# A change to a kernel

A Trainium2 kernel in raw Bass. Each change is traced through the code before it is run; then its result is given, and at the end why.

## The inputs

From the reference program:

~~~python
D_MODEL = 1024
BATCH = 1
SEQ = 256
DEPTH = 2
N_META = 16
D_ATTN = D_MODEL // 2
D_RNN = D_MODEL - D_ATTN
N_HEADS = 8
QK_NOPE = 64
QK_ROPE = 32
QK_HEAD = QK_NOPE + QK_ROPE
V_HEAD = D_ATTN // N_HEADS
Q_LORA = 384
KV_LORA = 256
ROPE_BASE = 10000.0
N_RNN_BLOCKS = 8
RNN_BLOCK = D_RNN // N_RNN_BLOCKS
CONV_W = 4
LRU_C = 8.0
D_FF = 2816
N_EXPERTS = 8
TOP_K = 2
D_FF_EXPERT = 1408
Q_BLOCK = 128
EPS = 1e-6
N_DENSE = (DEPTH + 1) // 2
N_MOE = DEPTH // 2
SPLITS = (Q_LORA, Q_LORA + KV_LORA, Q_LORA + KV_LORA + QK_ROPE, Q_LORA + KV_LORA + QK_ROPE + D_RNN)
D_IN = Q_LORA + KV_LORA + QK_ROPE + 2 * D_RNN
kernel_name = "hymba_mla_rglru_moe_trunk"
~~~

The reference program's inputs, by name, type and shape:

~~~text
x: float32 [1, 256, 1024]
positions: int32 [1, 256]
meta_tokens: float32 [16, 1024]
norm_mix_g: float32 [2, 1024]
w_in: float32 [2, 1024, 1696]
q_norm_g: float32 [2, 384]
w_uq: float32 [2, 384, 768]
kv_norm_g: float32 [2, 256]
w_ukv: float32 [2, 256, 1024]
q_head_g: float32 [2, 96]
k_head_g: float32 [2, 96]
conv_w: float32 [2, 4, 512]
conv_b: float32 [2, 512]
w_a: float32 [2, 8, 64, 64]
b_a: float32 [2, 512]
w_i: float32 [2, 8, 64, 64]
b_i: float32 [2, 512]
lru_lambda: float32 [2, 512]
attn_out_g: float32 [2, 512]
rnn_out_g: float32 [2, 512]
w_out: float32 [2, 1024, 1024]
norm_ffn_g: float32 [2, 1024]
ffn_w_gate: float32 [1, 1024, 2816]
ffn_w_up: float32 [1, 1024, 2816]
ffn_w_down: float32 [1, 2816, 1024]
router_w: float32 [1, 1024, 8]
moe_w_gate: float32 [1, 8, 1024, 1408]
moe_w_up: float32 [1, 8, 1024, 1408]
moe_w_down: float32 [1, 8, 1408, 1024]
~~~

## The kernel

This version passes the check below. Parts that the changes do not touch are left out, as marked.

~~~python
import concourse.bass as bass
from concourse import mybir
from concourse.alu_op_type import AluOpType as ALU
from contextlib import ExitStack, contextmanager
import numpy as np
F32 = mybir.dt.float32
F32R = mybir.dt.float32r
I32 = mybir.dt.int32
U32 = mybir.dt.uint32
ACT = mybir.ActivationFunctionType
AX = mybir.AxisListType
P = 128
# ... lines 13 to 16 left out
DEPTH = 2
DH2 = D // 2
CH = DH2 // P
NH, NOPE, ROPE = 8, 64, 32
# ... lines 21 to 23 left out
QC, KVC = QL // P, KVL // P
D_IN = QL + KVL + ROPE + 2 * DH2
CONV = 4
FF = 2816
FC = FF // P
NE, FE = 8, 1408
# ... lines 30 to 34 left out
SPL = 4
# ... lines 36 to 51 left out
C_LAST = C_TOK + 2
# ... lines 53 to 102 left out
class Block:
    def __init__(self, bank, order, before, per_order=0, per_before=0):
        self.bank, self.order, self.before = bank, order, before
        self.per_order, self.per_before = per_order, per_before
    def ready(self, i=0):
        return self.order + 1 + self.per_order * i
    def emptied(self, i=0):
        return self.before + self.per_before * i
class Plan:
    def __init__(self):
        self.order, self.before, self.blocks, self.turn = 0, [0] * 8, {}, 0
    def add(self, name, bank=None):
        if bank is None:
            bank, self.turn = self.turn % 4, self.turn + 1
        self.blocks[name] = Block(bank, self.order, self.before[bank])
        self.order += 1
        self.before[bank] += 1
    def loop(self, name, banks, times):
        per = [banks.count(b) for b in range(8)]
        for j, b in enumerate(banks):
# ... lines 123 to 128 left out
        self.eng, self.sem, self.base, self.n = eng, sem, 0, 0
# ... lines 130 to 144 left out
XR0 = QL + KVL + ROPE
W_IN_COLS = [(0, QL), (QL, KVL + ROPE), (XR0, GC), (XR0 + GC, GC), (XR0 + DH2, GC), (XR0 + DH2 + GC, GC)]
CHUNK_OF_IN = [0, 1, 2, 3, 6, 7]
UQ, UKV, WO = 4, 5, 8
W_IN_PIECES = [(0, m * P, P) for m in range(QC)] + [(1, 0, P), (1, P, P), (1, KVL + ROPE - QKH, QKH)]
W_IN_PIECES += [(j, m * P, P) for j in range(2, 6) for m in range(2)]
IN_BLOCKS = [("q", c) for c in range(QC)] + [("kv", 0), ("kv", 1), ("kr", 0)]
IN_BLOCKS += [("xr", c) for c in range(CH)] + [("gt", c) for c in range(CH)]
NB = len(IN_BLOCKS)
N_IN = NB - QC + PARTS
ATTENTION = [[("gt", 1), ("scores", 0), ("scores", 1), ("scores", 2), ("gt", 2), ("gt", 3), ("meta", 0),
              ("values", 0), ("values", 1), ("values", 2)],
             [("gt", 1), ("scores", 1), ("scores", 2), ("gt", 2), ("gt", 3), ("values", 1), ("values", 2)]]
OUT_BANK = (7, 4, 5)
VAR_AT = 8
AHEAD = 2
WARM = 5
P_BANK = (6, 7, 2)
GT_BANK = ((6, 5, 4, 7), (6, 5, 4, 5))
N_FF = 2 * (FF // GC) + KD
MIX0 = [0, PER_MIX + N_FF]
# ... lines 166 to 171 stand in the diff
        def add(*name, bank=None):
            pl.add((l, *name), bank)
        for k, (n, c) in enumerate(IN_BLOCKS[:NB - CH]):
            add(n, c, bank={("kv", 1): 6, ("kr", 0): 7}.get((n, c)))
            if k == QC - 1:
                add("n1part", bank=4)
            if k == QC:
                add("n1ss", bank=4)
            if (n, c) == ("xr", 1):
                add("latss", bank=4)
            if (n, c) == ("xr", 3):
# ... lines 183 to 197 stand in the diff
        for j in range(2):
            add("kn", j)
        add("v", 0, bank=6)
        for j in range(2, NH // 2):
            add("kn", j)
        add("qkss", bank=4)
        add("v", 1, bank=5)
        add("v", 2, bank=7)
# ... lines 206 to 208 left out
        for what, t in ATTENTION[l]:
            if what == "scores":
                for h in range(NH if t else 1):
                    add("s", t, h, bank=None if t else 6)
            elif what == "gt":
                add("gt", t, bank=GT_BANK[l][t])
            elif what == "meta":
                add("p", t, META, bank=6)
            elif what == "values":
                if t:
                    for i, h in enumerate(items(t)):
# ... lines 220 to 234 left out
        if l == 0:
            for j, b in enumerate((0, 1, 2, 3)):
# ... lines 237 to 274 left out
def build(nc, ins, out):
    pl = plan_blocks()
    B = pl.blocks
    positions = ins["positions"]
    with ExitStack() as ctx:
        def sem(name):
            return ctx.enter_context(nc.semaphore(name))
        def sb(name, shape, dt=F32, to=ctx):
            return to.enter_context(nc.sbuf_tensor(name, shape, dt))
        ps = ctx.enter_context(nc.psum_tensor("ps", [P, 8, 512], F32))
# ... lines 285 to 290 left out
        u32 = sb("u32", [P, KD, T])
# ... lines 292 to 305 left out
        gdiag = sb("gdiag", [P, 2, CH, P])
        hba = sb("hba", [P, DEPTH * CH])
        hbi = sb("hbi", [P, DEPTH * CH])
# ... lines 309 to 320 left out
        xr = sb("xr", [P, CH, T + CONV - 1], to=mixer)
        gt = sb("gt", [P, CH, T], to=mixer)
        xc = sb("xc", [P, CH, T], to=mixer)
        ta = sb("ta", [P, CH, T], to=mixer)
        tb = sb("tb", [P, CH, T], to=mixer)
        kr = sb("kr", [P, 3, T], to=mixer)
        qT = sb("qT", [P, NH, T], to=mixer)
        kT = sb("kT", [P, NH, T], to=mixer)
        vt = sb("vt", [P, 3, DH2], to=mixer)
        other = ExitStack()
        ksq = sb("ksq", [P, NH, T], to=other)
# ... lines 332 to 390 left out
        filled = sem("filled")
        emptied = [sem(f"emptied{b}") for b in range(8)]
# ... lines 393 to 418 left out
        lat_done = sem("lat_done")
        krg_done = sem("krg_done")
        krsq_done = sem("krsq_done")
        xc_done = sem("xc_done")
        ti_done = sem("ti_done")
# ... lines 424 to 439 left out
        n2_filled = sem("n2_filled")
        n2_part = sem("n2_part")
        n2_root = sem("n2_root")
        n1_root = sem("n1_root")
        rn_power = sem("rn_power")
        qscale_done = sem("qscale_done")
        sc_done = sem("sc_done")
        exp_done = sem("exp_done")
# ... lines 448 to 453 stand in the diff
        sgff = sem("sgff")
        aff_done = sem("aff_done")
        ahi_done = sem("ahi_done")
        alo_done = sem("alo_done")
        angle = sem("angle")
        sine = sem("sine")
        splus = sem("splus")
        splus_e = sem("splus_e")
# ... lines 462 to 489 left out
        def col(name, l, k=0, rows=slice(0, P)):
            first, per = ROWS[name]
            n = first + l * per + k
            return vec[rows, n:n + 1]
        def fill(eng, b, i=0):
            if b.before or b.per_before:
                if isinstance(b.emptied(i), int) and b.emptied(i) == 0:
                    return
                eng.wait_ge(emptied[b.bank], b.emptied(i))
        def bank(b, rows=slice(0, P), cols=slice(0, T)):
            return ps[rows, b.bank, cols]
# ... lines 501 to 512 left out
        def later(k):
            return [PARTS + 3] if k == 0 else [k + SPL + 1] if k >= QC else []
# ... lines 515 to 552 left out
        def matmul3(pe, dst, w, xs, start, stop, swap=False):
# ... lines 554 to 564 left out
        def _(sp):
# ... lines 566 to 570 left out
            def mixer_loads(l):
                pieces = {0: 4, 1: 7, 2: 9, 3: 11, 6: 13, 7: 15, 8: 17, 9: 19, 10: 21, 11: 23}
                for j in range(PER_MIX):
# ... lines 574 to 601 left out
                    if j == 3:
                        if l:
                            sp.wait_ge(filled, B[0, "wi", CH - 1].ready())
# ... lines 605 to 634 left out
            def expert_loads(done):
                with sp.Fori(0, NE) as e:
                    for j in range(PER_EXPERT):
                        n = MOE0 + j
                        freed(n, need_lo=MOES0 + 2 * (j - RAW + 1) + EP * (e + done))
                        if j < 8:
                            hf, kind, kk = j // 4, j // 2 % 2, j % 2
# ... lines 642 to 659 left out
        def _(pool):
# ... lines 661 to 667 left out
            pool.tensor_scalar(hbi[:, :], vec[:, fi:fi + n], 0.5, None, ALU.mult).then_inc(hba_done, 1)
# ... lines 669 to 720 left out
            for l in range(DEPTH):
                pool.wait_ge(lat_done, 5 * l + 5)
# ... lines 723 to 747 left out
                if l == 0:
                    pool.wait_ge(filled, B[l, "p", 0, META].ready())
# ... lines 750 to 800 left out
        def _(act):
# ... lines 802 to 812 left out
            def split(s, land, src, i=0, chunks=0):
# ... lines 814 to 819 left out
                elif s >= SPL:
# ... lines 821 to 823 left out
                    else:
                        act.wait_ge(filled, piece_used(s - SPL) + 2 * chunks * i)
                act.activation(placed(whi, s, src), src, ACT.Copy).then_inc(hi_done, 1)
            def mix(l, *js):
                for j in js:
                    split(SPLIT0[l] + j, *mix_piece(l, j))
            def ff(c, i=0, chunks=0):
                split(FFS0 + c, *ff_piece(c), i, chunks)
            def take(b, dst, func=ACT.Copy, rows=slice(0, P), cols=slice(0, T), done=None, i=0, **kw):
                act.wait_ge(filled, b.ready(i))
                act.activation(dst, bank(b, rows, cols), func, **kw).then_inc(emptied[b.bank], 1)
            def chunk(phase, c, c0, split_it=True):
                act.wait_ge(h_done, KD * phase + c + 1)
                l, g = divmod(phase, 2)
                if split_it:
                    act.activation(uhi[:, c, c0:T], hT[:, c, c0:T], ACT.Copy,
                                   scale=col(("norm_mix_g", "norm_ffn_g")[g], l, c)).then_inc(uhi_done, 1)
                dst = u32 if split_it else qT
                act.activation(dst[:, c, c0:T], hT[:, c, c0:T], ACT.Square).then_inc(nsq_done, 1)
            def root_all(b, dst, n, done):
                act.wait_ge(filled, b.ready())
                act.activation(dst, bank(b), ACT.Sqrt, bias=eps[:, :], scale=1.0 / n).then_inc(emptied[b.bank], 1)
                act.wait_ge(emptied[b.bank], b.before + 1)
                mark().then_inc(done, 1)
            def root_rows(b, rows):
                act.wait_ge(filled, b.ready())
# ... lines 850 to 853 left out
            def first_high(c):
                act.wait_ge(x_in[c // 2], 16)
                act.activation(uhi[:, c, :], hT[:, c, :], ACT.Copy, scale=col("norm_mix_g", 0, c)).then_inc(uhi_done, 1)
            def first_squares(cs):
                for c in cs:
                    act.activation(u32[:, c, :], hT[:, c, :], ACT.Square).then_inc(nsq_done, 1)
            def tables():
                act.wait_ge(angle, 1)
                act.activation(sinT[:, :], rope[:, 2, :], ACT.Sin).then_inc(sine, 1)
                act.wait_ge(angle, 2)
                act.activation(cosT[:, :], rope[:, 3, :], ACT.Sin).then_inc(sine, 1)
                act.wait_ge(splus, 1)
                act.activation(spt[:, 1, :], spt[:, 0, :], ACT.Exp, scale=-1.0).then_inc(splus_e, 1)
# ... lines 867 to 870 left out
            def tokens_high(hf):
                for t in range(2):
                    b = B["ut", t, hf]
                    act.wait_ge(filled, b.ready())
                    v = slice(t * D + hf * 512, t * D + hf * 512 + 512)
                    act.activation(uhi[:, :, :].rearrange("p k t -> p (k t)")[:, v], ps[:, b.bank, :], ACT.Copy)                       .then_inc(tok_hi, 1)
            act.wait_ge(vec_in, 16)
            for m in range(PARTS):
                first_high(2 * m)
                first_high(2 * m + 1)
                mix(0, m)
            first_squares(range(KD))
            mix(0, PARTS, PARTS + 1, PARTS + 2)
            for l in range(DEPTH):
                c0 = first_token(l)
                if l:
                    mix(l, 0, 1)
                    chunk(2, KD - 2, 0)
                    chunk(2, KD - 1, 0)
                    mix(l, 2, 3, PARTS, PARTS + 1, PARTS + 2)
                take(B[l, "n1part"], rsb[:, :])
                root_all(B[l, "n1ss"], rsb[:, :], ROPE * D, n1_root)
                for k, (name, c) in enumerate(IN_BLOCKS[:NB - CH]):
                    if (name, c) == ("xr", 2):
                        root_rows(B[l, "latss"], 2 * ROPE)
                    if name == "xr" and c == 0:
                        act.wait_ge(cq_raw, 6 * l + 6)
                        act.activation(u32[:, 0:QC, :], cq[:, :, :], ACT.Square).then_inc(squares, 1)
                        act.activation(u32[:, QC:QC + KVC, :], ckv[:, :, :], ACT.Square).then_inc(squares, 1)
                        act.activation(kr[NOPE:QKH, 2, :], kr[NOPE:QKH, 0, :], ACT.Square).then_inc(krsq_done, 1)
                    mix(l, *later(k))
                    if (name, c) == ("xr", 2):
# ... lines 903 to 914 stand in the diff
                        act.wait_ge(filled, b.ready())
# ... lines 916 to 932 stand in the diff
                    for c in range(CH):
                        n = l * CH + c
                        act.activation(xr[:, c, 0:T], ta[:, c, :], ACT.Exp, bias=nsp4[:, n:n + 1], scale=nsp4[:, n:n + 1])
                    mark().then_inc(decay_done, 1)
                    act.wait_ge(decay_done, l + 1)
                def decay_tanh():
                    for c in range(CH):
                        n = l * CH + c
                        act.activation(ta[:, c, :], ta[:, c, :], ACT.Tanh, bias=sp4[:, n:n + 1], scale=sp4[:, n:n + 1])\
                           .then_inc(th_done, 1)
# ... lines 943 to 951 stand in the diff
                act.wait_ge(s_done, l + 1)
                act.activation(ta[:, :, :], ta[:, :, :], ACT.Sqrt, scale=0.25).then_inc(root_done, 1)
                for t in range(3):
                    value_block(t)
                b = B[l, "qrt"]
                act.wait_ge(filled, b.ready())
                for t in range(3):
                    n = TILES[t][1]
                    heads_at = ps[0:n, b.bank, P * t:P * t + P].rearrange("p (g i) -> p g i", i=ROPE)[:, :, 0:2]
                    q = act.activation(rt[0:n, t, :].rearrange("p (g i) -> p g i", i=2), heads_at, ACT.Copy, scale=QKH ** -0.5)
# ... lines 962 to 964 left out
                def gate_square(c):
                    act.wait_ge(gt_done, CH * l + c + 1)
                    act.activation(ta[:, c, :], gt[:, c, :], ACT.Square).then_inc(gsq_done, 1)
                def gate_tanh(c):
                    act.wait_ge(ginner, CH * l + c + 1)
                    act.activation(ta[:, c, :], ta[:, c, :], ACT.Tanh, scale=0.7978845608028654 * 0.044715).then_inc(gtanh, 1)
                def rnn_square(c):
                    act.wait_ge(rnn_done, CH * l + c + 1)
                    act.activation(ta[:, c, :], xc[:, c, :], ACT.Square).then_inc(squares, 1)
                def exponential(t, h):
                    lead, n = TILES[t]
                    keys = lead + n
                    act.activation(scores[t][0:n, h, 0:keys], scores[t][0:n, h, 0:keys], ACT.Exp,
                                   bias=small[0:n, t, 1, h:h + 1], accum_out=small[0:n, t, 2, h:h + 1]).then_inc(exp_done, 1)
                def turned(t, h):
                    b = B[l, "p", t, h]
                    act.wait_ge(filled, b.ready())
                    if h >= 3:
                        act.wait_ge(pv_done, SUMS0[l, t] + h - 2)
                    act.activation(pT[:, h % 3, 0:t * P], ps[:, b.bank, 0:t * P], ACT.Copy).then_inc(emptied[b.bank], 1)
                def out_high(t):
                    lead, n = TILES[t]
                    b = B[l, "ot", t]
                    act.wait_ge(filled, b.ready())
                    turns = ps[:, b.bank, :].rearrange("p (c n) -> p c n", n=P)[:, :, 0:n]
                    act.activation(mx[:, 0, :, lead:lead + n], turns, ACT.Copy).then_inc(mixhi, CH)
                def rn_high(c):
                    act.wait_ge(rnn_done, CH * l + c + 1)
                    act.activation(rnh[:, c, c0:T], xc[:, c, c0:T], ACT.Copy, scale=col("rnn_out_g", l, c)).then_inc(mixhi, 1)
                def exponentials(t, after=None):
                    act.wait_ge(sc_done, len(tiles(0)) * l + tiles(l).index(t) + 1)
# ... lines 996 to 1024 left out
                act.wait_ge(filled, b.ready())
# ... lines 1026 to 1075 left out
                if l == 0:
# ... lines 1077 to 1079 left out
                    act.activation(rsb[:, :], ps[:, 4, 0:T], ACT.Copy).then_inc(n2_part, 1)
                    act.wait_ge(n2_filled, 2)
                    act.activation(rsb[:, :], ps[:, 4, 0:T], ACT.Sqrt, bias=eps[:, :], scale=1.0 / (ROPE * D)).then_inc(n2_root, 1)
                    def tanh_gate(k):
                        act.wait_ge(gs_done, k)
                        act.activation(tff[:, :, :], gsf[:, :, :], ACT.Tanh, scale=0.5).then_inc(sgff, 1)
                    with act.Fori(0, 5) as i:
                        for g in range(2):
# ... lines 1088 to 1094 left out
                            act.activation(ahi[:, bass.ds(4 * i + 2 * g, 2), :], aff[:, :, :], ACT.Copy).then_inc(ahi_done, 1)
# ... lines 1096 to 1101 left out
                    act.activation(ahi[:, 20:22, :], aff[:, :, :], ACT.Copy).then_inc(ahi_done, 1)
# ... lines 1103 to 1111 left out
            def experts(p):
                e0 = NE * p
                base = [XB[b] * NE * p for b in range(2)]
                def tokens(low, i):
                    for b in range(4):
                        act.wait_ge(xg_full, 8 * PAIRS * p + 4 * low + b + 1 + 8 * i)
                        act.activation((xel if low else xeh)[:, 2 * b:2 * b + 2, :, :],
                                       ps[:, b, :].rearrange("p (k h n) -> p k h n", k=2, h=2), ACT.Copy).then_inc(xg_free, 1)
                def result(e, side, early=False):
# ... lines 1121 to 1124 left out
                    act.activation(ysb[:, side, :], ps[:, 4:6, :].rearrange("p b n -> p (b n)"), ACT.Copy,
                                   scale=slotg[:, side, 0:1]).then_inc(y_done, 1)
                def expert(e, half, gathers, more, first=False):
                    n0 = [base[bk] + XB[bk] * e for bk in range(2)]
                    used = W0 + EP * (e + e0)
                    def sigmoid(hf, width):
                        act.wait_ge(w_used, used + 8 * hf + 4)
                        act.wait_ge(slot_done, e + e0 + 1)
                        act.activation(sg[:, 0:2 * width].rearrange("p (b n) -> p b n", b=2), ps[:, 0:2, 0:width],
                                       ACT.Tanh, scale=slotg[:, half, 1:2]).then_inc(sg_done, 1)
                    def turned(k0, bks):
                        for bk, cnt, blk in bks:
                            act.wait_ge(xr_full[bk], n0[bk] + blk)
                            act.activation(heh[:, k0:k0 + cnt, :], ps[:, 6 + bk, 0:cnt * P].rearrange("p (k n) -> p k n", k=cnt),
                                           ACT.Copy).then_inc(xr_hi[bk], 1)
# ... lines 1140 to 1178 left out
                for hf in range(2):
# ... lines 1180 to 1184 left out
                    act.activation(ysb[:, 1, v], ps[:, 4 + hf, :], ACT.Copy, scale=slotg[:, 1, 0:1])                       .then_inc(y_done if hf else half_done, 1)
# ... lines 1186 to 1194 left out
        def _(dve):
            ch = Chain(dve, d_link)
            link = ch.link
            dve.memset(gdiag[:, :, :, :], 0.0).then_inc(zeroed, 1)
# ... lines 1199 to 1212 left out
            def mix(l, *js):
                for j in js:
                    lo(SPLIT0[l] + j, *mix_piece(l, j))
# ... lines 1216 to 1224 left out
            def low_chunk(phase, c, c0):
                l, g = divmod(phase, 2)
                dve.wait_ge(uhi_done, KD * phase + c + 1)
                dve.scalar_tensor_tensor(ulo[:, c, c0:T], hT[:, c, c0:T], col(("norm_mix_g", "norm_ffn_g")[g], l, c),
                                         uhi[:, c, c0:T].bitcast(F32), ALU.mult, ALU.subtract).then_inc(ulo_done, 1)
            dve.wait_ge(vec_in, 16)
            for m in range(PARTS):
                low_chunk(0, 2 * m, 0)
                low_chunk(0, 2 * m + 1, 0)
                mix(0, m)
            for m in range(PARTS):
                dve.wait_ge(x_in[m], 16)
            dve.engine_nop().then_inc(h_done, KD)
            mix(0, PARTS, PARTS + 1, PARTS + 2)
            for l in range(DEPTH):
                c0 = first_token(l)
                if l:
                    mix(l, 2, 3, PARTS, PARTS + 1, PARTS + 2)
# ... lines 1243 to 1245 left out
                def scaled(name, c):
                    b = B[l, name, c]
                    r = slice(NOPE, QKH) if name == "kr" else slice(0, P)
                    dst = {"q": cq[:, c % QC, :], "kv": ckv[:, c % KVC, :], "kr": kr[r, 0, :], "xr": xr[:, c, CONV - 1:],
                           "gt": gt[:, c, :]}[name]
                    dve.wait_ge(filled, b.ready())
                    dve.tensor_tensor(dst, bank(b, r), rsb[r, :], ALU.mult).then_inc(emptied[b.bank], 1)
                    dve.wait_ge(emptied[b.bank], b.before + 1)
                def convolution(c):
                    cw = [vec[:, ROWS["conv_w"][0] + (l * CONV + j) * CH + c:][:, 0:1] for j in range(CONV)]
                    link(dve.tensor_scalar(xc[:, c, :], xr[:, c, 0:T], cw[0], col("conv_b", l, c), ALU.mult, ALU.add))
                    for j in range(1, CONV):
                        q = dve.scalar_tensor_tensor(xc[:, c, :], xr[:, c, j:j + T], cw[j], xc[:, c, :], ALU.mult, ALU.add)
                        if j < CONV - 1:
                            link(q)
                    q.then_inc(xc_done, 1)
                for k, (name, c) in enumerate(IN_BLOCKS[:NB - CH]):
                    if (name, c) == ("xr", 0):
                        link(dve.memset(xr[:, :, 0:CONV - 1], 0.0))
                    scaled(name, c)
                    if name != "xr":
                        dve.engine_nop().then_inc(cq_raw, 1)
                    if (name, c) == ("xr", CH - 1):
                        for bc, lat, g, cs in (("cqbc", cq, "q_norm_g", QC), ("kvbc", ckv, "kv_norm_g", KVC)):
                            b = B[l, bc]
                            dve.wait_ge(filled, b.ready())
                            for m in range(cs):
# ... lines 1273 to 1285 stand in the diff
                def gelu_gate(c):
                    scaled("gt", c)
                    dve.engine_nop().then_inc(gt_done, 1)
                gelu_gate(0)
                mix(l, *(j for k in range(NB - SPL - CH + 1, NB - CH - 1) for j in later(k)))
                dve.wait_ge(ti_done, l + 1)
                dve.wait_ge(xc_done, CH * (l + 1))
                link(dve.scalar_tensor_tensor(tb[:, :, :], tb[:, :, :], 1.0, xc[:, :, :], ALU.add, ALU.mult))
                decay = xr[:, :, 0:T]
# ... lines 1295 to 1298 left out
                dve.wait_ge(filled, b.ready())
                dve.wait_ge(krsq_done, l + 1)
                if not l:
                    dve.wait_ge(sine, 2)
# ... lines 1303 to 1306 left out
                for j in range(2):
                    b = B[l, "rot", j]
                    dve.wait_ge(filled, b.ready())
                    dve.tensor_tensor(ksq[:, 6 + j, :], bank(b), sinT[:, :], ALU.mult).then_inc(emptied[b.bank], 1)
                    link(dve.tensor_tensor(ksq[:, 4 + j, :], ksq[:, 4 + j, :], cosT[:, :], ALU.mult))
                    for i in range(4):
                        g = slice(ROPE * i, ROPE * (i + 1))
                        q = dve.tensor_tensor(qT[r, 4 * j + i, :], ksq[g, 6 + j, :], ksq[g, 4 + j, :], ALU.add)
                    if j == 0:
# ... lines 1316 to 1321 stand in the diff
                dve.tensor_tensor(tb[:, :, :], tb[:, :, :], ta[:, :, :], ALU.mult).then_inc(b_done, 1)
                n = slice(0, NOPE)
                for h in range(0, NH, 2):
                    b, b1 = B[l, "kbc", h], B[l, "kbc", h + 1]
                    assert b1.bank == b.bank + 1
                    dve.wait_ge(filled, b1.ready())
                    if h == 0:
                        dve.wait_ge(ksq_done, l + 1)
                        dve.wait_ge(vec_done, 1)
                    two = slice(b.bank, b.bank + 2)
                    dve.scalar_tensor_tensor(kT[n, h:h + 2, :], kT[n, h:h + 2, :], gqk[n, l:l + 1], ps[n, two, 0:T],
                                             ALU.mult, ALU.mult)
                    both = kr[r, 1:2, :].to_broadcast([ROPE, 2, T])
                    dve.tensor_tensor(kT[r, h:h + 2, :], both, ps[r, two, 0:T], ALU.mult).then_inc(emptied[b1.bank], 1)
                    dve.engine_nop().then_inc(emptied[b.bank], 1)
                dve.wait_ge(b_done, l + 1)
                def scan(*cs):
                    for c in cs:
                        dve.tensor_tensor_scan(xc[:, c, :], decay[:, c, :], tb[:, c, :], 0.0, ALU.mult, ALU.add)
                gelu_gate(1)
                dve.wait_ge(qscale_done, l + 1)
                def meta_maxima():
# ... lines 1344 to 1350 left out
                    dve.wait_ge(filled, b.ready())
# ... lines 1352 to 1356 left out
                def maxima(t):
# ... lines 1358 to 1362 left out
                    for h in range(NH):
                        b = B[l, "s", t, h]
                        dve.wait_ge(filled, b.ready())
                        q = dve.tensor_tensor_reduce(out=scores[t][0:n, h, 0:keys], in0=ps[0:n, b.bank, 0:keys],
                                                     in1=con[0:n, m0:m0 + keys], scale=rt[0:n, t, h:h + 1],
# ... lines 1368 to 1374 left out
                def turned(t, h):
                    b = B[l, "p", t, h]
                    cols = t * P if h < META else TILES[t][1]
                    dve.wait_ge(filled, b.ready())
# ... lines 1379 to 1381 left out
                def averages(t):
                    n = TILES[t][1]
                    o = osb_of(t)
                    dve.wait_ge(exp_done, NH * (len(tiles(0)) * l + tiles(l).index(t) + 1))
# ... lines 1386 to 1389 left out
                    dve.wait_ge(filled, b.ready())
# ... lines 1391 to 1407 left out
                def out_low(t):
                    lead, n = TILES[t]
                    b = B[l, "ot", t]
                    dve.wait_ge(filled, b.ready())
# ... lines 1412 to 1422 left out
                def group_sums():
                    b = B[l, "rnpart"]
                    dve.wait_ge(filled, b.ready())
                    dve.tensor_copy(tb[:, 0, c0:T], bank(b, cols=slice(c0, T))).then_inc(emptied[b.bank], 1)
                def rn_variance():
                    b = B[l, "rnvar"]
                    dve.wait_ge(filled, b.ready())
# ... lines 1430 to 1437 left out
                def gelu_times(c):
                    dve.wait_ge(gtanh, CH * l + c + 1)
                    link(dve.scalar_tensor_tensor(ta[:, c, :], ta[:, c, :], 1.0, gt[:, c, :], ALU.add, ALU.mult))
                    dve.scalar_tensor_tensor(xc[:, c, :], ta[:, c, :], 0.5, xc[:, c, :], ALU.mult, ALU.mult).then_inc(rnn_done, 1)
# ... lines 1442 to 1489 left out
                dve.engine_nop().then_inc(mixlo, 1)
# ... lines 1491 to 1495 left out
                def tokens_low(t, hf):
# ... lines 1497 to 1501 left out
                    if t:
                        dve.engine_nop().then_inc(tok_lo, 1)
                b = B[l, "rnbc"]
                dve.wait_ge(emptied[b.bank], b.before + 1)
                for m in range(KD):
                    b = B[l, "wo", m]
                    dve.wait_ge(filled, b.ready())
# ... lines 1509 to 1527 left out
                if l == 0:
# ... lines 1529 to 1531 left out
                    def group(banks, k, gate_at, m, lows):
# ... lines 1533 to 1536 left out
                        dve.engine_nop().then_inc(gs_done, 1)
# ... lines 1538 to 1546 left out
                        dve.engine_nop().then_inc(aff_done, 1)
# ... lines 1548 to 1551 left out
                    dve.engine_nop().then_inc(alo_done, 1)
# ... lines 1553 to 1562 left out
                    for m in range(KD):
                        i, q = divmod(m, 4)
                        b = B["dn", q]
                        dve.wait_ge(filled, b.ready(i))
                        link(dve.tensor_tensor(gsf[:, m % 2, :], bank(b), rsb[:, :], ALU.mult))
                        dve.engine_nop().then_inc(emptied[b.bank], 1)
# ... lines 1569 to 1587 left out
            dve.wait_ge(filled, b.ready())
# ... lines 1589 to 1603 left out
            last = con[:, C_LAST:C_LAST + 2].rearrange("p (t o) -> p t o", o=1).to_broadcast([P, 2, NE])
# ... lines 1605 to 1607 left out
            dve.wait_ge(filled, b.ready())
            link(dve.tensor_tensor(pos[:, :, 0:NE], ps[:, b.bank, 0:2 * NE].rearrange("p (t e) -> p t e", t=2),
                                   wtok[:, :, :], ALU.add))
            dve.engine_nop().then_inc(emptied[b.bank], 1)
            hot(0, 0)
            b = B[1, "n2ss"]
            dve.wait_ge(filled, b.ready())
            dve.tensor_scalar(rv[:, 3:5], ps[:, b.bank, 0:2], 1.0 / D, EPS, ALU.mult, ALU.add).then_inc(var_done, 1)
            dve.engine_nop().then_inc(emptied[b.bank], 1)
            tokens_low(1, 1)
            dve.engine_nop().then_inc(hact_done, 1)
            dve.engine_nop().then_inc(gate_read, 1)
# ... lines 1620 to 1626 left out
            def shares():
# ... lines 1628 to 1643 left out
                for j in range(2):
                    scale = rtmp[:, 4, 2 * j:2 * j + 2].rearrange("p (t o) -> p t o", o=1).to_broadcast([P, 2, NE])
# ... lines 1646 to 1654 left out
                for bk in range(2):
                    dve.engine_nop().then_inc(xr_free[bk], 1)
            def experts(p):
# ... lines 1658 to 1660 left out
                def slots(e, side, full):
# ... lines 1662 to 1672 left out
                    dve.engine_nop().then_inc(xr_free[0], 1)
# ... lines 1674 to 1740 left out
        def _(pe):
# ... lines 1742 to 1774 left out
            for l in range(DEPTH):
                c0 = first_token(l)
                def query_latents():
                    for part in range(PARTS):
                        s = SPLIT0[l] + part
                        chunk_ready(s)
                        for c in range(QC):
# ... lines 1782 to 1784 left out
                            for k in range(2):
# ... lines 1786 to 1790 left out
                                q = matmul3(pe, bank(b), w, normed_in(kk, slice(0, T)), kk == 0, kk == KD - 1)
# ... lines 1792 to 1795 left out
                def w_in_block(k):
                    name, c = IN_BLOCKS[k]
                    b = B[l, name, c]
                    fill(pe, b)
                    dense_block(b, SPLIT0[l] + PARTS - QC + k, range(KD), W_IN_PIECES[k][2], 0, normed_in).then_inc(filled, 1)
                query_latents()
                for k, (name, c) in enumerate(IN_BLOCKS[:NB - CH]):
                    if k >= QC:
                        w_in_block(k)
                    if k == QC - 1:
                        b = B[l, "n1part"]
                        fill(pe, b)
                        pe.wait_ge(nsq_done, 2 * KD * l + KD)
                        total_by_groups(b.bank, u32).then_inc(filled, 1)
                    if k == QC:
                        b = B[l, "n1ss"]
                        fill(pe, b)
                        total(b.bank).then_inc(filled, 1)
                    if (name, c) == ("xr", 1):
                        b = B[l, "latss"]
                        fill(pe, b)
                        pe.wait_ge(squares, (2 + CH) * l + 2)
                        pe.wait_ge(con_in, 16)
                        for c in range(QC + KVC):
                            k, second = divmod(c, 2)
                            n, at = (KVC, C_LATK) if second else (QC, C_LATQ)
                            q = pe.matmul(ps[ROPE * second:ROPE * (second + 1), b.bank, 0:T], con[:, at:at + ROPE],
                                          u32[:, QC * second + k, :], start=(k == 0), stop=(k == n - 1), skip_group_check=True)
                        q.then_inc(filled, 1)
                    if (name, c) == ("xr", CH - 1):
                        pe.wait_ge(rows_done, ROWS_DONE[l, "lat"])
                        for row, bc in enumerate(("cqbc", "kvbc")):
                            b = B[l, bc]
                            fill(pe, b)
                            spread(b.bank, ROPE * row).then_inc(filled, 1)
                def gate_half(c, half):
                    k = NB - CH + c
                    b = B[l, "gt", c]
                    ks = range(half * KD // 2, (half + 1) * KD // 2)
                    if half == 0:
                        fill(pe, b)
                    q = dense_block(b, SPLIT0[l] + PARTS - QC + k, ks, W_IN_PIECES[k][2], 0, normed_in, start=half == 0, stop=half == 1)
                    if half:
                        q.then_inc(filled, 1)
                w_in_block(NB - CH)
# ... lines 1841 to 1847 stand in the diff
                        for i, h in enumerate(heads):
                            c = h * QKH + at
                            q = pe.matmul(bank(b, slice(width * i, width * (i + 1))), wq[:, k, c:c + width], cq[:, k, :],
                                          start=(k == 0), stop=(k == QC - 1), skip_group_check=True)
                    q.then_inc(filled, 1)
# ... lines 1853 to 1869 stand in the diff
                pe.wait_ge(krg_done, l + 1)
                pe.matmul(bank(b, r), con[r, C_ROT + NOPE:C_ROT + QKH], kr[r, 1, :], start=True, stop=True).then_inc(filled, 1)
                for j in range(2):
                    b, raw_q = B[l, "rot", j], B[l, "qro", j]
                    fill(pe, b)
                    pe.wait_ge(emptied[raw_q.bank], raw_q.before + 1)
                    pe.matmul(bank(b), con[:, C_ROT:C_ROT + P], ksq[:, 4 + j, :], start=True, stop=True).then_inc(filled, 1)
                n = MIX0[l] + UKV
                wkv = raw[:, n % RAW, 0:KVC * NH * (NOPE + VH)].rearrange("p (k c) -> p k c", k=KVC)
                pe.wait_ge(landed[n % RAW], 16 * (n // RAW + 1))
                pe.wait_ge(lat_done, 5 * l + 5)
                def key_pairs(js):
                    for j in js:
                        b = B[l, "kn", j]
                        fill(pe, b)
                        for k in range(KVC):
                            for i in range(2):
                                at = (2 * j + i) * (NOPE + VH)
                                q = pe.matmul(bank(b, slice(NOPE * i, NOPE * (i + 1))), wkv[:, k, at:at + NOPE], ckv[:, k, :],
                                              start=(k == 0), stop=(k == KVC - 1), skip_group_check=True)
                        q.then_inc(filled, 1)
                def value_block(t):
                    lead, m = TILES[t]
                    b = B[l, "v", t]
                    fill(pe, b)
                    if t == 0:
                        pe.wait_ge(spread_done, l + 1)
                    for k in range(KVC):
                        wv = wkv[:, k, :].rearrange("p (h d) -> p h d", h=NH)[:, :, NOPE:]
# ... lines 1899 to 1906 left out
                fill(pe, b)
                pe.wait_ge(krsq_done, l + 1)
                for part in (0, 1, 3, 2):
                    if part == 2:
                        pe.wait_ge(ksq_done, l + 1)
                    for g in range(NH // 2):
                        w, sq = ((con[:, C_PAIR + 2:C_PAIR + 2 + ROPE], u32[:, g, :]),
                                 (con[:, C_QR + g % 2 * 4:C_QR + g % 2 * 4 + ROPE], u32[:, 4 + g // 2, :]),
                                 (con[:, C_PAIR:C_PAIR + ROPE], ksq[:, g, :]),
                                 (con[r, C_KR:C_KR + ROPE], kr[r, 2, :]))[part]
                        q = pe.matmul(ps[ROPE * g:ROPE * (g + 1), b.bank, 0:T], w, sq, start=(part == 0), stop=(part == 2),
# ... lines 1918 to 1927 left out
                for h in range(NH):
                    b = B[l, "kbc", h]
                    fill(pe, b)
                    spread(b.bank, h // 2 * ROPE + 2 + h % 2, QKH).then_inc(filled, 1)
# ... lines 1932 to 2011 left out
                def out_turned(t):
# ... lines 2013 to 2015 left out
                    pe.wait_ge(on_done, len(tiles(0)) * l + tiles(l).index(t) + 1)
# ... lines 2017 to 2084 left out
                else:
                    def group(banks, s, per, i, emp):
# ... lines 2087 to 2089 left out
                        for m, ks in steps:
# ... lines 2091 to 2103 left out
                            if not per and m == 0:
                                pe.wait_ge(emptied[4], B["ff", 0].before)
                                pe.wait_ge(nsq_done, 2 * KD)
                                total_by_groups(4, u32).then_inc(n2_filled, 1)
# ... lines 2108 to 2174 left out
            def experts(p):
# ... lines 2176 to 2193 left out
                def expert(e, half, pair, gathers, first=False):
# ... lines 2195 to 2198 left out
                    def hidden(hf, kind, width, js):
                        for c in js:
                            sl = weights(8 * hf + 4 * kind + c)
                            if c == 0:
                                pe.wait_ge((gate_read, hact_done)[kind], 2 * (e + e0) + hf + 1)
# ... lines 2204 to 2315 left out
~~~

## The check

Each version is built for the chip and then run in the instruction-level simulator with its race detector on. The run must end, and the outputs must be finite and agree with the reference within bounds. A version can fail by a data race, a semaphore race, a deadlock, NaN or inf, wrong values, a read of memory that it has not written, or a refusal by the build. The simulator fills memory that was never written with NaN and refuses most reads of bytes that still belong to an earlier tile.

## Change 1, to the kernel above

~~~diff
--- before.py
+++ after.py
@@ -166,6 +166,8 @@
 SPLIT0 = [0, MIX_SPLIT + 2 * N_FF]
 FF0, FFS0 = PER_MIX, MIX_SPLIT
 MOE0, MOES0 = MIX0[1] + PER_MIX, SPLIT0[1] + MIX_SPLIT
+FIRST_HEADS = [("gates", 0), ("gates", 1), ("qro", 0), ("qro", 1), ("gates", 2), ("qn", 0), ("gates", 3)] \
+    + [("qn", j) for j in range(1, NH // 2)]
 def plan_blocks():
     pl = Plan()
     for l in range(DEPTH):
@@ -183,15 +185,12 @@
                 add("cqbc", bank=4)
                 add("kvbc", bank=5)
                 add("gt", 0, bank=6)
-        for b in range(2):
-            add("qro", b)
-        for j in range(2):
-            add("qn", j)
-        for n in ("wa", "wi"):
-            for c in range(CH):
-                add(n, c)
-        for j in range(2, NH // 2):
-            add("qn", j)
+        for name, c in FIRST_HEADS:
+            if name == "gates":
+                add("wa", c)
+                add("wi", c)
+            else:
+                add(name, c)
         add("krr", bank=6)
         for b in range(2):
             add("rot", b, bank=4 + b)
@@ -448,6 +447,7 @@
         pv_done = sem("pv_done")
         on_done = sem("on_done")
         mixhi = sem("mixhi")
+        last_square = sem("last_square")
         mixlo = sem("mixlo")
         rnlo = sem("rnlo")
         gs_done = sem("gs_done")
@@ -903,12 +903,18 @@
                         if not l:
                             tables()
                         mark(ACT.Tanh)
-                def query_ropes():
-                    for j in range(2):
-                        b = B[l, "qro", j]
+                def query_ropes(j):
+                    b = B[l, "qro", j]
+                    act.wait_ge(filled, b.ready())
+                    act.activation(ksq[:, 4 + j, :], bank(b), ACT.Copy, scale=col("q_rope_g", l))
+                    act.activation(u32[:, 4 + j, :], bank(b), ACT.Square).then_inc(emptied[b.bank], 1)
+                def recurrence_gates(c):
+                    n = l * CH + c
+                    for name, dst, bias in (("wa", ta, hba), ("wi", tb, hbi)):
+                        b = B[l, name, c]
                         act.wait_ge(filled, b.ready())
-                        act.activation(ksq[:, 4 + j, :], bank(b), ACT.Copy, scale=col("q_rope_g", l))
-                        act.activation(u32[:, 4 + j, :], bank(b), ACT.Square).then_inc(emptied[b.bank], 1)
+                        act.activation(dst[:, c, :], bank(b), ACT.Tanh, bias=bias[:, n:n + 1], scale=0.5)\
+                           .then_inc(emptied[b.bank], 1)
                 def pairs(name, dst, sq, js):
                     for j in js:
                         b = B[l, name, j]
@@ -916,17 +922,18 @@
                         for i in range(2):
                             act.activation(dst[0:NOPE, 2 * j + i, :], bank(b, slice(NOPE * i, NOPE * (i + 1))), ACT.Copy)
                         act.activation(sq[:, j, :], bank(b), ACT.Square).then_inc(emptied[b.bank], 1)
-                query_ropes()
-                pairs("qn", qT, u32, range(2))
                 act.wait_ge(hba_done, 1)
-                for name, dst, bias in (("wa", ta, hba), ("wi", tb, hbi)):
-                    for c in range(CH):
-                        b = B[l, name, c]
-                        n = l * CH + c
-                        act.wait_ge(filled, b.ready())
-                        act.activation(dst[:, c, :], bank(b), ACT.Tanh, bias=bias[:, n:n + 1], scale=0.5)\
-                           .then_inc(emptied[b.bank], 1)
+                act.wait_ge(sine, 2)
+                last = FIRST_HEADS.index(("gates", CH - 1))
+                for what, j in FIRST_HEADS[:last + 1]:
+                    if what == "gates":
+                        recurrence_gates(j)
+                    elif what == "qro":
+                        query_ropes(j)
+                    else:
+                        pairs("qn", qT, u32, (j,))
                 mark().then_inc(ti_done, 1)
+                act.wait_ge(ti_done, l + 1)
                 act.wait_ge(vec_done, 1)
                 act.wait_ge(xc_done, CH * (l + 1))
                 def decay_exp():
@@ -943,9 +950,13 @@
                 def value_block(t):
                     take(B[l, "v", t], vt[:, t, :], cols=slice(0, DH2))
                 decay_exp()
-                pairs("qn", qT, u32, range(2, NH // 2))
+                pairs("qn", qT, u32, range(1, 3))
                 decay_tanh()
-                pairs("kn", kT, ksq, range(NH // 2))
+                pairs("qn", qT, u32, range(3, NH // 2))
+                pairs("kn", kT, ksq, range(NH // 2 - 1))
+                b = B[l, "kn", NH // 2 - 1]
+                act.wait_ge(filled, b.ready())
+                act.activation(ksq[:, NH // 2 - 1, :], bank(b), ACT.Square).then_inc(last_square, 1)
                 mark().then_inc(ksq_done, 1)
                 mark(ACT.Sqrt)
                 root_rows(B[l, "qkss"], P)
@@ -1273,13 +1284,16 @@
                                 dve.scalar_tensor_tensor(lat[:, m, :], lat[:, m, :], col(g, l, m), bank(b), ALU.mult,
                                                          ALU.mult).then_inc(lat_done, 1)
                             dve.engine_nop().then_inc(emptied[b.bank], 1)
-                    if k < NB - SPL - CH + 1:
+                    if name != "xr":
                         mix(l, *later(k))
                     if (name, c) == ("xr", 0):
                         convolution(0)
                     if (name, c) == ("xr", 1):
+                        mix(l, *later(k - 1))
                         rows(l, "lat", 2 * ROPE)
-                for c in range(1, CH):
+                    if (name, c) == ("xr", 2):
+                        convolution(1)
+                for c in range(2, CH):
                     convolution(c)
                 r = slice(NOPE, QKH)
                 dve.tensor_scalar(kr[r, 1, :], kr[r, 0, :], col("k_head_g", l, 0, r), None, ALU.mult).then_inc(krg_done, 1)
@@ -1316,6 +1330,11 @@
                         dve.wait_ge(th_done, CH * (l + 1))
                         dve.scalar_tensor_tensor(ta[:, :, :], square, 1.0, ta[:, :, :], ALU.add, ALU.mult).then_inc(s_done, 1)
                 q.then_inc(qrot_done, 1)
+                b = B[l, "kn", NH // 2 - 1]
+                dve.wait_ge(last_square, l + 1)
+                for i in range(2):
+                    q = dve.tensor_copy(kT[0:NOPE, NH - 2 + i, :], bank(b, slice(NOPE * i, NOPE * (i + 1))))
+                q.then_inc(emptied[b.bank], 1)
                 mix(l, *later(NB - CH - 1))
                 rows(l, "qk", P)
                 dve.wait_ge(root_done, l + 1)
@@ -1841,7 +1860,6 @@
                 n = MIX0[l] + UQ
                 wq = raw[:, n % RAW, 0:QC * NH * QKH].rearrange("p (k c) -> p k c", k=QC)
                 pe.wait_ge(landed[n % RAW], 16 * (n // RAW + 1))
-                pe.wait_ge(lat_done, 5 * l + 3)
                 def query_block(b, heads, at, width):
                     fill(pe, b)
                     for k in range(QC):
@@ -1853,17 +1871,20 @@
                 def query_pairs(js):
                     for j in js:
                         query_block(B[l, "qn", j], (2 * j, 2 * j + 1), 0, NOPE)
-                for j in range(2):
-                    query_block(B[l, "qro", j], range(4 * j, 4 * j + 4), NOPE, ROPE)
-                query_pairs(range(2))
                 pe.wait_ge(gdiag_in, 64 * (l + 1))
-                for kind, name in enumerate(("wa", "wi")):
-                    for c in range(CH):
-                        b = B[l, name, c]
-                        fill(pe, b)
-                        pe.wait_ge(xc_done, CH * l + c + 1)
-                        pe.matmul(bank(b), gdiag[:, kind, c, :], xc[:, c, :], start=True, stop=True).then_inc(filled, 1)
-                query_pairs(range(2, NH // 2))
+                for what, j in FIRST_HEADS:
+                    if what == "gates":
+                        pe.wait_ge(xc_done, CH * l + j + 1)
+                        for kind, name in enumerate(("wa", "wi")):
+                            b = B[l, name, j]
+                            fill(pe, b)
+                            pe.matmul(bank(b), gdiag[:, kind, j, :], xc[:, j, :], start=True, stop=True).then_inc(filled, 1)
+                    elif what == "qro":
+                        if j == 0:
+                            pe.wait_ge(lat_done, 5 * l + 3)
+                        query_block(B[l, "qro", j], range(4 * j, 4 * j + 4), NOPE, ROPE)
+                    else:
+                        query_pairs((j,))
                 r = slice(NOPE, QKH)
                 b = B[l, "krr"]
                 fill(pe, b)
~~~

### Trace

1. Hunks in order.
- `FIRST_HEADS` is a new list interleaving gates, `qro` and `qn`.
- `plan_blocks` adds blocks in that order, which changes the rotating banks 0-3 and the `filled` numbers.
- `last_square` is a new semaphore.
- ACT: `query_ropes(j)` and `recurrence_gates(c)` are per index, consumed up to gates 3. There are new waits on `sine` and `ti_done`. `qn` pairs are split 1-2 and 3. `kn` 3 gets only a Square on ACT, into `ksq[:, 3]`.
- DVE: split lows for k=6 move after `scaled("xr", 1)`, and `convolution(1)` moves to xr 2.
- DVE: two copies of `kn` 3 into `kT[0:64, 6:8]`, incrementing `emptied`.
- PE: the `lat_done` wait moves to `qro` 0, and blocks are issued from `FIRST_HEADS`.

2. Plan numbers. `IN_BLOCKS` through xr takes rotating turns for q0-2, kv0 and xr0-3, since kv1 and kr have banks 6 and 7. That is eight turns, so the next bank in layer 0 is 0.
- New banks in layer 0: wa0 0, wi0 1, wa1 2, wi1 3, qro0 0, qro1 1, wa2 2, wi2 3, qn0 0, wa3 1, wi3 2, qn1 3, qn2 0, qn3 1.
- Then kn0 2, kn1 3, kn2 0, kn3 1. Old and new both add 14 blocks, so the turn afterwards is unchanged. The assert `b1.bank == b.bank + 1` is therefore unaffected.

3. Does PE issue in plan order? For gates it runs wa then wi per j, and the plan adds `wa`, then `wi`. `qro` and `query_pairs((j,))` follow the same list. Each block increments `filled` once. The numbers agree, 14 against 14.

4. Does ACT consume in an order that cannot block PE? `last` is index 6, so the slice covers gates 0, 1, qro 0, 1, gates 2, qn 0, gates 3. Next come `range(1, 3)`, tanh, and `range(3, NH // 2)`, which is 3. All four qn are taken once.
- Refill waits: qro0 needs wa0 emptied, wa2 needs wa1, qn0 needs qro0, qn1 needs wi2, qn3 needs wa3. Each predecessor is earlier in ACT's order. No cycle appears.

5. Gate inputs. PE waits `xc_done, CH * l + j + 1`. DVE does convolution 0 at xr 0, 1 at xr 2, then 2 and 3 after the loop, so the counts arrive in index order. Wa2 waits for 3. DVE reaches convolution 2 after the `cqbc` and `kvbc` multiplies, which PE filled before gt 0 and all heads. That wait is satisfiable. `convolution(1)` reads `xr[:, 1, :]`, whose write was closed by `dve.wait_ge(emptied[b.bank], b.before + 1)` in `scaled`; the left padding was closed by `link(dve.memset(...))`.

6. Does dropping `pe.wait_ge(lat_done, 5 * l + 3)` from the front expose `cq`? Gates read only `gdiag` and `xc`. The first `cq` reader is qro 0, and the wait is there under `if j == 0`. qn follows it on PE, so it is covered.

7. Split lows. NB=14, and the old condition was k<7. New: k=0..5 through `name != "xr"`, then k-1=6 at xr 1. `range(NB - SPL - CH + 1, NB - CH - 1)` gives 7 and 8, and 9 comes last. Nothing is skipped or doubled. `later(6)` is split 11.
- With PARTS=4 (KD 8, two chunks per part) block k uses split k+1, so split 11 is gt 0. Xr1, xr2 and xr3 need splits 8, 9 and 10, made at k=3, 4 and 5. Thus DVE's wait for xr1 does not depend on the moved low.
- `rows(l, "lat")` still follows the low of split 11. ACT reaches `root_rows` after the high of split 12, which needs split 8 used, which is xr1 filled. That closes too. The body of `freed` is left out; by the `pieces` table chunk 3 needs 11 lows (splits 0-10), all done by k=5.

8. ACT's new self waits. `sine` reaches 2 in `tables()`, called for l=0 at xr 2, earlier on the same queue. `ti_done` l+1 comes from the `mark()` just before. Neither can hang. `mark` is after gates 3, so DVE's `ti_done` wait still means all of `tb` is written, and `decay_exp` reads complete `ta`.

9. Early writes of `ta` and `tb` in layer 1: can they meet layer 0 readers? ACT waits for wa0, PE waited `xc_done` 5, and DVE issued that after its layer 0 work. ACT's own readers are covered by the same chain: DVE had waited for `gtanh`, which the last of them increments, before it issued that. The `u32[:, 4]` square of qro0 overwrites a latent square read by PE in `latss`; qro0's `filled` comes later than latss on PE, whose matmuls complete in order. The aliasing of `rope` is in lines left out; the added `sine` wait orders ACT's table reads before those writes.

10. Gdiag reload. SP waits `B[0, "wi", CH - 1].ready()`. In the new plan wi3 is still the last gate block, so every `gdiag` read is finished. The PE wait for `gdiag_in` now precedes qro. The load is issued at j == 3, before the wq chunk 4, so no dependence on qro arises.

11. kn 3, the new cross-engine access. ACT waits `filled`, squares bank 1 and increments `last_square`. DVE waits `last_square, l + 1`, then reads bank 1. A PSUM collision between ACT and DVE reads would be an error, as the Trainium skill's PSUM page says, but that wait separates them. PE's next use of bank 1 is kbc 3, with `fill` waiting for kn3's `before + 1`. That count is now given once, by DVE; ACT's Square gives `last_square` instead. The total matches.

12. Can `emptied[1]` be met by the wrong increment? Before kn3 was filled, PE had waited for qn3's ACT increment, so DVE's increment cannot overtake it. The rot wait on `raw_q.before + 1` precedes kn3 on PE. It is ordered.

13. Is the new `kT` write visible to its reader? The DRAIN alone does not make a DVE read-after-write safe (Trainium skill, VectorE page). The reader is the h=6 `scalar_tensor_tensor`, behind `filled` of kbc 7. PE issued kbc 7 after kbc 3, which waited for the second copy's increment. The first copy, without an increment, is earlier on the strict FIFO queue. The path is complete. Reads for h=0..4 touch heads 0-5 only.

14. `ksq_done` follows the Square of kn3 in `mark()`, so PE's part 2 reads of `ksq[:, 3]` are covered. The operands are legal: fp32 PSUM source at partition 0 or 64, SBUF destination at 0, one tensor input.

15. Deadlock around it: DVE reaches the copy after rot 0, 1 and `th_done`. ACT needs qn1, qn2 for tanh, which PE issues before krr and rot. Kn3 needs v0, whose bank 6 needs krr emptied by DVE before rot. `rows(l, "qk")` comes after the copy, while ACT's `ksq_done` does not wait for it. No loop.

16. Weighing: no fault was found. The riskiest new access is DVE reading bank 1 of kn 3 and writing `kT`, closed by `dve.wait_ge(last_square, l + 1)` and by kbc 3's `fill`. The residual risk is aliasing or waits in left-out lines. The forecast is a pass.

Verdict before the run: it passes the check (chance of passing: 86 in 100).

### Result

The version passed the check.

## Why change 1 passed

A near version failed with a data race:

~~~text
PsumBankConflict: PSUM bank conflict (core 0): Activation READ(ps) and the earlier DVE READ(ps) both use PSUM bank 1, partitions 0-31, and nothing orders them: the earlier instruction is DVE instruction #98 and engine Activation is only synchronized with DVE instructions through #82.
Prior Instruction I-3284 : DVE TensorCopy wait:S[filled]>=38 out=[dt.float32@kT_set+1632:[[2176, 64], [1, 272]]] in=[dt.float32@ps_set+512:[[4096, 64], [1, 272]]] 
Current Instruction I-864 : ACT Activation wait:S[filled]>=38 out=[dt.float32@ksq_set+816:[[2176, 128], [1, 272]]] in=[dt.float32@ps_set+512:[[4096, 128], [1, 272]], 0, 1, 0] func=ActivationFunctionType.Square  update:S[last_square]++1
~~~

From that version to this one:

~~~diff
--- before.py
+++ after.py
@@ -1332,9 +1332,8 @@
                 q.then_inc(qrot_done, 1)
                 b = B[l, "kn", NH // 2 - 1]
-                dve.wait_ge(filled, b.ready())
+                dve.wait_ge(last_square, l + 1)
                 for i in range(2):
-                    dve.tensor_copy(kT[0:NOPE, NH - 2 + i, :], bank(b, slice(NOPE * i, NOPE * (i + 1))))
-                dve.wait_ge(last_square, l + 1)
-                dve.engine_nop().then_inc(emptied[b.bank], 1)
+                    q = dve.tensor_copy(kT[0:NOPE, NH - 2 + i, :], bank(b, slice(NOPE * i, NOPE * (i + 1))))
+                q.then_inc(emptied[b.bank], 1)
                 mix(l, *later(NB - CH - 1))
                 rows(l, "qk", P)
~~~

The easiest place to break was `kn` 3, whose PSUM bank two engines now read. ACT squares it into `ksq` and DVE copies its halves into `kT`. This version has ACT signal `last_square`, and `dve.wait_ge(last_square, l + 1)` stands before both copies, so DVE reads only after ACT's read has completed.

The near version put `dve.wait_ge(filled, b.ready())` there and waited for `last_square` only after the copies. Its message shows that: both the DVE TensorCopy and the ACT Square wait on `S[filled]>=38` and read `ps_set+512`, bank 1. Recounted, `kn` 3 of layer 0 is block 38 in the plan and rotates to bank 1. ACT was synchronized with DVE only through #82, while the copy is #98.

The deciding rule comes from the message and from the PSUM page: reads by two engines of one bank and quadrant collide too.

The release also holds: ACT no longer increments `emptied` for this block, and `q.then_inc(emptied[b.bank], 1)` on the second copy gives the single count. In the old kernel ACT alone read the block, through `pairs("kn", kT, ksq, range(NH // 2))`.

The trace in hindsight. The forecast was right. Step 11 decided it: it asked whether the two reads could collide and closed that with the `last_square` wait, which the near version shows to be necessary. The recount agrees: 14 head blocks, `kn` 3 in bank 1 for layer 0, `later(6)` giving split 11. Steps 11 and 13 name `kbc` 3 as the next user of bank 1, though the lines that add the `kbc` blocks are left out. Step 15 relies on PE's issue order for the key and value blocks and on DVE's krr read, both partly left out; step 7 on the unseen body of `freed`; step 9 leaves the `rope` aliasing open. The pass settles these doubts for the simulator; a chip was not run.

To carry over. When part of a PSUM block's evacuation moves to a second engine and both engines read the same bank and quadrant, check that one reader waits for the other's completion, not only for `filled`; and where the plan counts one release per block, as here, check that the bank's release is counted once, after the last read.
